# A change to a kernel

A Trainium2 kernel in raw Bass. Each change is traced through the code before it is run; then its result is given, and at the end why.

## The inputs

From the reference program:

~~~python
D_MODEL = 1024
BATCH = 1
SEQ = 2048
DEPTH = 1
D_MIX = D_MODEL
D_RET = D_MIX // 2
D_POOL = D_MIX - D_RET
RET_HEADS = 8
RET_HEAD_DIM = D_RET // RET_HEADS
RET_CHUNK = 128
ROPE_BASE = 10000.0
POOL_WINDOWS = (2, 4, 8, 16)
POOL_GROUPS = len(POOL_WINDOWS)
POOL_GROUP_DIM = D_POOL // POOL_GROUPS
D_IN_PROJ = 4 * D_RET + D_POOL
N_EXPERTS = 32
TOP_K = 4
D_EXPERT = D_MODEL
SWIGLU_LIMIT = 7.0
SWIGLU_ALPHA = 1.702
PLE_DIM = 256
NORM_EPS = 1e-5
GN_EPS = 1e-5
D_MIX_2 = D_MODEL
ATTN_WIDTH = D_MIX_2 // 2
SSM_WIDTH = D_MIX_2 - ATTN_WIDTH
QK_NOPE_DIM = 128
QK_ROPE_DIM = 64
V_HEAD_DIM = 128
N_ATTN_HEADS = ATTN_WIDTH // V_HEAD_DIM
Q_RANK = D_MODEL // 4
KV_RANK = D_MODEL // 8
ROPE_THETA = 10000.0
Q_BLOCK = 128
SSM_GROUP_CH = 16
SSM_GROUPS = SSM_WIDTH // SSM_GROUP_CH
SSM_STATE = 64
DT_MIN = 1e-3
DT_MAX = 1e-1
EPS = 1e-6
SPLITS = (Q_RANK, KV_RANK, QK_ROPE_DIM, ATTN_WIDTH, SSM_WIDTH, SSM_WIDTH)
D_IN = sum(SPLITS)
_drawn_inputs = setup_inputs
def setup_inputs(seed=0):
    out = dict(first_inputs(seed))
    for name, value in second_inputs(seed + 1).items():
        if name != "x":
            out[name + "_2"] = value
    return out
def setup_inputs(seed=0):
    import zlib
    import numpy as np
    out = dict(_drawn_inputs(seed))
    spreads = {}
    factors = {'expert_b_gate_up': 4.244,
     'expert_b_down': 3.424,
     'norm_ple_w': 37.163,
     's5_lam_re_2': 200.0,
     'b_glu_2': 8.0,
     's5_lam_im_2': 30.176,
     's5_log_dt_2': 31.552,
     's5_b_re_2': 41.736,
     's5_b_im_2': 42.016,
     's5_c_re_2': 41.368,
     's5_c_im_2': 41.968}
    for name, (base, spread) in spreads.items():
        noise = np.random.default_rng([zlib.crc32(name.encode()), seed]).standard_normal(out[name].shape)
        drawn = base * np.exp(spread * noise) if base else spread * noise
        out[name] = __import__('jax').numpy.asarray(drawn.astype(out[name].dtype))
    for name, factor in factors.items():
        out[name] = (out[name] * factor).astype(out[name].dtype)
    return out
~~~

## The kernel

This version passes the check below. Parts that the changes do not touch are left out, as marked.

~~~python
from contextlib import ExitStack
import math
import numpy as np
import concourse.bass as bass
from concourse import mybir
F32 = mybir.dt.float32
I32 = mybir.dt.int32
U32 = mybir.dt.uint32
ALU = mybir.AluOpType
ACT = mybir.ActivationFunctionType
AX = mybir.AxisListType.X
P = 128
SEQ, D = 2048, 1024
TILES = SEQ // P
KD = D // P
BANK = 512
# ... lines 17 to 20 left out
PROJ = 4 * D_RET + 512
# ... lines 22 to 30 left out
E, TOPK, CAP = 32, 4, SEQ
FF = 1024
# ... lines 33 to 37 left out
        self.eng, self.sem, self.base, self.n = eng, sem, 0, 0
    def start(self, base):
        self.base, self.n = base, 0
    def link(self, ins):
        self.n += 1
        ins.then_inc(self.sem, 1)
        self.eng.wait_ge(self.sem, self.base + self.n)
# ... lines 45 to 50 left out
def rsqrt(dve, ch, y, x, t, done=None):
    ch.link(dve.tensor_scalar(t.bitcast(I32), x.bitcast(I32), 1, None, ALU.logical_shift_right))
    ch.link(dve.tensor_scalar(y.bitcast(I32), t.bitcast(I32), -1.0, 1597463007.0, ALU.mult, ALU.add))
    for step in range(3):
        ch.link(dve.tensor_tensor(t, y, y, ALU.mult))
        ch.link(dve.scalar_tensor_tensor(t, t, -0.5, x, ALU.mult, ALU.mult))
        last = dve.scalar_tensor_tensor(y, t, 1.5, y, ALU.add, ALU.mult)
# ... lines 58 to 64 left out
    for part in (TWO_PI_HI, TWO_PI_MID, TWO_PI_LO):
# ... lines 66 to 71 left out
def mixer_phase(nc, I, S):
    with ExitStack() as ctx:
        sb = lambda name, shape, dt=F32: ctx.enter_context(nc.sbuf_tensor(name, shape, dt))
        pb = lambda name, w: ctx.enter_context(nc.psum_tensor(name, [P, w], F32))
        sem = lambda name: ctx.enter_context(nc.semaphore(name))
        w_in = sb("w_in_sb", [P, KD, PROJ])
# ... lines 78 to 88 left out
        before = sb("before", [P, P])
# ... lines 90 to 103 left out
        iota_e = sb("iota_e", [P, E])
        first_slot = sb("first_slot", [P, E])
# ... lines 106 to 148 left out
        slot = sb("slot", [P, E])
# ... lines 150 to 153 left out
        cnt = sb("cnt", [P, E])
        cnt_i = sb("cnt_i", [P, E], I32)
        cnt_e = sb("cnt_e", [P, E])
        zero_e = sb("zero_e", [P, E])
        zero_y = sb("zero_y", [P, P])
        ends = sb("ends", [P, E])
        which = w_in[:, 0, 0:TILES * TOPK * E].rearrange("p (n e) -> p n e", e=E)
# ... lines 161 to 165 left out
        Y = pb("Y", BANK)
# ... lines 167 to 173 left out
        ctx.callback(clear_semaphores, nc, dict(s))
        s.update({n: S["keep"].enter_context(nc.semaphore(n)) for n in ('scattered',)})
        block = ctx.enter_context(nc.Block())
# ... lines 177 to 183 stand in the diff
            def load_x(t, par):
                sp.dma_start(x_sb[:, par, :], x_t[bass.ds(t, 1)].squeeze(0)).then_inc(s["x_loaded"], 16)
            sp.dma_start(gain_mix[:, :], I["norm_mix_w"][0].rearrange("(k p) -> p k", p=P)).then_inc(s["loads"], 16)
            sp.dma_start(gain_out[:, 0:4], I["ret_gn_w"][0].rearrange("(k p) -> p k", p=P)).then_inc(s["loads"], 16)
            sp.dma_start(gain_out[:, 4:8], I["pool_scale"][0].rearrange("(k p) -> p k", p=P)).then_inc(s["loads"], 16)
            sp.dma_start(gain_moe[:, :], row(I["norm_moe_w"][0])).then_inc(s["loads"], 16)
            sp.dma_start(bias_rt[:, :], row(I["router_b"][0])).then_inc(s["loads"], 16)
# ... lines 191 to 193 left out
            sp.dma_start(S["tok_list"].rearrange("(p n) o -> p (n o)", p=P), zero_i[:, :]).then_inc(s["list_zeroed"], 16)
            for k in range(KD):
                sp.dma_start(w_in[:, k, :], I["w_in"][0, k * P:(k + 1) * P, :]).then_inc(s[f"w_in_rows{k}"], 16)
            sp.dma_start(w_rt[:, :, :], I["router_w"][0].rearrange("(k p) e -> p k e", p=P)).then_inc(s["weights"], 16)
            sp.dma_start(w_pool[:, :, :], I["pool_w"][0].rearrange("g c d -> c g d")).then_inc(s["weights"], 16)
            for k in range(KD):
                sp.dma_start(w_out[:, k, :], I["w_out"][0, k * P:(k + 1) * P, :]).then_inc(s["weights"], 16)
            sp.wait_ge(s["x_loaded"], 16)
            load_x(1, 1)
            def body(t, par, has_x):
                sp.wait_ge(s["h_done"], t + 1)
                sp.dma_start(h_t[bass.ds(t, 1)].squeeze(0), x_sb[:, par, :]).then_inc(s["h_stored"], 16)
                sp.wait_ge(s["hn_done"], t + 1)
                sp.dma_start(hn_t[bass.ds(t, 1)].squeeze(0), hn_sb[:, :]).then_inc(s["hn_stored"], 16)
                if has_x:
# ... lines 209 to 215 stand in the diff
                    body(i * 2 + (1 + u), (1 + u) % 2, True)
            for t in (13, 14, 15):
# ... lines 218 to 220 left out
            sp.wait_ge(s["y_zeroed"], 16 * TILES)
        @block.gpsimd
        def _(pool):
            ch = Chain(pool, s["pool_chain"])
            ch.link(pool.memset(zero_i, 0))
            pool.sem_inc(s["pool_setup"], 1)
# ... lines 227 to 247 left out
            def body(t):
                pool.wait_ge(s["pos_done"], t + 1)
                pool.sem_inc(s["slots_seen"], 1)
                for k in range(TOPK):
                    pool.indirect_dma_start(
                        S["tok_list"], bass.IndirectOffsetOnAxis(ap=pos_cur[:, k:k + 1], axis=0),
                        tok_cur[:, :], None).then_inc(s["scattered"], 16)
# ... lines 255 to 259 left out
        def _(act):
# ... lines 261 to 282 left out
            def body(t, par, has_prev, has_next):
# ... lines 284 to 297 left out
                act.activation(tanh_g[:, :], vgu[:, par, BANK:2 * BANK], ACT.Tanh,
                               scale=0.5).then_inc(s["tanh_done"], 1)
# ... lines 300 to 309 left out
                for n, done in enumerate(("h_half", "h_done")):
                    cols = slice(n * BANK, (n + 1) * BANK)
# ... lines 312 to 350 left out
        def _(dve):
# ... lines 352 to 390 left out
            def place(t, has_prev=True):
# ... lines 392 to 404 left out
                dve.tensor_scalar(S["gates"][:, bass.ds(t * TOPK, TOPK)], ex[:, :], exrec[:, :], None,
                                  ALU.mult).then_inc(s["pos_done"], 1)
            def body(t, par, has_prev, has_next):
# ... lines 408 to 437 left out
                both = state[:, :, :, :].rearrange("p a h2 e -> p a (h2 e)")
# ... lines 439 to 452 left out
                for n, done in enumerate(("h_half", "h_done")):
                    cols = slice(n * BANK, (n + 1) * BANK)
# ... lines 455 to 485 left out
            with dve.Fori(0, 6) as i:
# ... lines 487 to 489 left out
                assert ch.n == 2 * BODY_LINKS, ch.n
            ch.start(base + 6 * 2 * BODY_LINKS)
            body(14, 0, True, True)
# ... lines 493 to 509 stand in the diff
            shape = [P, TILES * TOPK, E]
            ch.link(dve.tensor_tensor(which, iota_e[:, :].unsqueeze(1).to_broadcast(shape),
                                      e_of.unsqueeze(2).to_broadcast(shape), ALU.is_equal))
            ch.link(dve.tensor_tensor(which, which, to_row[:, :].unsqueeze(1).to_broadcast(shape), ALU.mult))
# ... lines 514 to 516 left out
        def _(pe):
# ... lines 518 to 629 left out
                    body(i * 2 + (1 + u), (1 + u) % 2, True, True)
            body(15, 1, True, False)
# ... lines 632 to 638 stand in the diff
STAGES = 5
UNITS = [(c, k, k + 2) for c in range(GU_CHUNKS) for k in range(0, KD, 2)] + [
    (GU_CHUNKS, 0, 2), (GU_CHUNKS, 2, 4), (GU_CHUNKS + 1, 0, 2), (GU_CHUNKS + 1, 2, 4), (GU_CHUNKS, 4, 6),
# ... lines 642 to 648 stand in the diff
def split_product(pe, out, high, low, short, w_high, w_low, ks, first, last):
    for k in ks:
        pe.matmul(out, high(k), w_high(k), start=(k == first), stop=False)
        pe.matmul(out, low(k), w_high(k), start=False, stop=False)
        mm = pe.matmul(out, short(k), w_low(k), start=False, stop=(k == last))
    return mm
def expert_phase(nc, I, S):
    with ExitStack() as ctx:
        sb = lambda name, shape, dt=F32: ctx.enter_context(nc.sbuf_tensor(name, shape, dt))
        pb = lambda name, w: ctx.enter_context(nc.psum_tensor(name, [P, w], F32))
        sem = lambda name: ctx.enter_context(nc.semaphore(name))
        w_hi = sb("w_hi", [P, CHUNKS_W, KD, BANK], F32R)
        w_lo = sb("w_lo", [P, CHUNKS_W, KD, BANK], BF16)
        stage = sb("stage", [P, STAGES, KP, BANK])
        b_gu = sb("b_gu", [P, 2 * FF])
        b_d = sb("b_d", [P, D])
# ... lines 665 to 677 stand in the diff
        act_of = lambda c: acted[:, c * (BANK // 2):(c + 1) * (BANK // 2)]
        GU = [pb(f"GU{n}", BANK) for n in range(3)]
        GU.append(GU[0])
# ... lines 681 to 687 stand in the diff
        st_in = [sem(f"st_in{b}") for b in range(STAGES)]
        bg_in = [s[f"bg_in{c}"] for c in range(GU_CHUNKS)]
        ctx.enter_context(nc.allow_non_contiguous_dma(reason="a tile's token numbers, a word per partition"))
        s.update({f"st_in{b}": x for b, x in enumerate(st_in)})
# ... lines 692 to 803 stand in the diff
                bias(n, 0)
                high(n, 1)
                high(n, 2)
                act.wait_ge(s["gu_ps"], g * GU_CHUNKS + 2)
# ... lines 808 to 812 left out
                act.wait_ge(s["gu_ps"], g * GU_CHUNKS + 3)
# ... lines 814 to 818 left out
                act.wait_ge(s["gu_ps"], g * GU_CHUNKS + 4)
# ... lines 820 to 823 left out
                high(n, 9)
                high(n, 10)
                high(n, 11)
# ... lines 827 to 838 stand in the diff
            bias_down(0)
# ... lines 840 to 848 stand in the diff
        @block.vector
        def _(dve):
            ch = Chain(dve, s["dve_chain"])
            dve.sem_inc(s["gu_taken"], 1)
            dve.sem_inc(s["y_taken"], 1)
            def low(e, m):
                c, ks, staged = place(m)
                dve.wait_ge(s["hi_done"], e * N_UNITS + (m + 1))
                dve.tensor_tensor(w_lo[:, c, ks, :], staged, w_hi[:, c, ks, :], ALU.subtract).then_inc(s["lo_done"], 1)
            def x_low(g):
# ... lines 859 to 904 stand in the diff
                low(n, 1)
                low(n, 2)
                gates(e, g, 1)
# ... lines 908 to 922 left out
                low(n, 11)
                a_low(g, 2)
                low(n, 12)
# ... lines 926 to 939 stand in the diff
                pe.wait_ge(s["rows_in"], g * 16 + 16)
                for k in range(KD):
                    mm = pe.transpose(TX[:, k * P:(k + 1) * P], rows[:, k * P:(k + 1) * P], ident[:, :])
                mm.then_inc(s["xT_ps"], 1)
            def transpose_act(g, n):
                pe.wait_ge(s["acted_ready"], g * GU_CHUNKS + (2, 3, 4)[n])
# ... lines 946 to 963 stand in the diff
                        pe.wait_ge(s["x_ready"], g * 2 + 2)
# ... lines 965 to 975 stand in the diff
                down(0, 0)
                down(1, 0)
                pe.wait_ge(s["a_ready"], g * 6 + 4)
# ... lines 979 to 982 left out
                pe.wait_ge(s["a_ready"], g * 6 + 6)
                down(0, 2)
                down(1, 2).then_inc(s["y_ps"], 1)
# ... lines 986 to 993 stand in the diff
Z_KV, Z_KR, Z_GA = Q_RANK, Q_RANK + KV_RANK, Q_RANK + KV_RANK + ROPE_D
Z_U, Z_GS = Z_GA + ATTN_W, Z_GA + ATTN_W + SSM_W
Z_CHUNKS = [(c, min(c + BANK, Z_COLS)) for c in range(0, Z_COLS, BANK)]
# ... lines 997 to 999 left out
def inv_rms(dve, ch, y, total, t, count, eps, done=None):
# ... lines 1001 to 1003 left out
def combine_phase(nc, I, S):
    with ExitStack() as ctx:
        sb = lambda name, shape, dt=F32: ctx.enter_context(nc.sbuf_tensor(name, shape, dt))
        pb = lambda name, w: ctx.enter_context(nc.psum_tensor(name, [P, w], F32))
# ... lines 1008 to 1010 left out
        w_hi = sb("w_in2_hi", [P, KD, Z_COLS], F32R)
        w_lo = sb("w_in2_lo", [P, KD, Z_COLS], BF16)
# ... lines 1013 to 1045 left out
        def _(sp):
            def load(t, par):
                sp.dma_start(h[:, par, :], h_t[bass.ds(t, 1)].squeeze(0)).then_inc(s["h_loaded"], 16)
                sp.dma_start(p_sb[:, par, :], p_t[bass.ds(t, 1)].squeeze(0)).then_inc(s["h_loaded"], 16)
            def store(t, par, has_next):
                sp.wait_ge(s["x2_done"], t + 1)
                sp.dma_start(x2_t[bass.ds(t, 1)].squeeze(0), h[:, par, :]).then_inc(s["x2_stored"], 16)
                if has_next:
                    sp.wait_ge(s["sumsq_2"], t + 1)
                    sp.wait_ge(s["x2T_ps"], t + 1)
                    sp.wait_ge(s["x2_stored"], t * 16 + 16)
                    load(t + 2, par)
                sp.wait_ge(s["z_sb"], (t + 1) * len(Z_CHUNKS))
                if not is_step(t, 0):
                    sp.wait_ge(s["z_stored"], t * 16)
                sp.dma_start(z_t[bass.ds(t, 1)].squeeze(0), z_sb[:, par, :]).then_inc(s["z_stored"], 16)
# ... lines 1062 to 1085 left out
        def _(pool):
            ch = Chain(pool, s["pool_chain"])
            make_identity(pool, ch, ident[:, :], s["ident_ready"])
            def gather(t, par, has_prev):
                if has_prev:
                    pool.wait_ge(s["y_used"], t)
                    pool.sem_inc(s["y_seen"], 1)
                ch.link(pool.tensor_copy(slots[par][:, :], S["pos"][:, bass.ds(t * TOPK, TOPK)]))
                pool.sem_inc(s["y_seen"], 1)
                for k in range(TOPK):
                    pool.indirect_dma_start(y_rows[:, k, :], None, S["y"], bass.IndirectOffsetOnAxis(
                        ap=slots[par][:, k:k + 1], axis=0)).then_inc(s["y_in"], 16)
                pool.wait_ge(s["y_in"], t * (16 * TOPK) + 16 * TOPK)
                pool.sem_inc(s["y_seen"], 1)
# ... lines 1100 to 1107 left out
        def _(act):
# ... lines 1109 to 1124 left out
            def gate(t):
# ... lines 1126 to 1135 left out
            def copy_z(t, par, n, has_prev):
                lo, hi = Z_CHUNKS[n]
# ... lines 1138 to 1142 left out
                act.activation(z_sb[:, par, lo:hi], Z[n % 2][:, 0:hi - lo], ACT.Copy,
                               scale=rstd_2[:, par:par + 1]).then_inc(s["z_sb"], 1)
# ... lines 1145 to 1177 left out
        def _(dve):
# ... lines 1179 to 1185 left out
            def combine(t, par):
                dve.wait_ge(s["y_in"], t * (16 * TOPK) + 16 * TOPK)
                dve.wait_ge(s["h_loaded"], t * 32 + 32)
                for k in range(TOPK):
                    last = dve.scalar_tensor_tensor(h[:, par, :], y_rows[:, k, :], S["gates"][:, bass.ds(t * TOPK + k, 1)],
# ... lines 1191 to 1307 left out
        sb = lambda name, shape, dt=F32: ctx.enter_context(nc.sbuf_tensor(name, shape, dt))
# ... lines 1309 to 1376 left out
            def store(t, par):
                sp.wait_ge(s["o_done"], t + 1)
                sp.sem_inc(s["o_seen"], 1)
                if t > 0:
                    sp.wait_ge(s["o_stored"], t * 16)
                sp.dma_start(attn_t[t], o_sb[:, par, :]).then_inc(s["o_stored"], 16)
# ... lines 1383 to 1391 left out
            pool.sem_inc(s["bf_zeroed"], 1)
# ... lines 1393 to 1697 left out
    for part in (e, t):
# ... lines 1699 to 1702 left out
        sb = lambda name, shape, dt=F32: ctx.enter_context(nc.sbuf_tensor(name, shape, dt))
# ... lines 1704 to 2117 left out
def output_phase(nc, I, S):
    with ExitStack() as ctx:
        sb = lambda name, shape, dt=F32: ctx.enter_context(nc.sbuf_tensor(name, shape, dt))
# ... lines 2121 to 2123 left out
        w_in = sb("w_6", [P, KS * SSM_W + KD * D])
        w_hi = sb("w_6_hi", [P, KS * SSM_W + KD * D], F32R)
        w_lo = sb("w_6_lo", [P, KS * SSM_W + KD * D], BF16)
# ... lines 2127 to 2140 left out
        pre = sb("pre6", [P, SSM_W])
# ... lines 2142 to 2166 left out
        z_t, a_t, y_t, x_t, out_t = tiles(S["z"]), tiles(S["attn"]), tiles(S["ssm"]), tiles(S["x2"]), tiles(S["out"])
# ... lines 2168 to 2170 left out
            def load(t, par):
                tile = bass.ds(t, 1)
                sp.dma_start(y_in[:, par, :], y_t[tile].squeeze(0)).then_inc(s["in_loaded"], 16)
                sp.dma_start(a_in[:, par, :], a_t[tile].squeeze(0)).then_inc(s["in_loaded"], 16)
                sp.dma_start(g_in[:, par, 0, :], z_t[tile, :, Z_GA:Z_U].squeeze(0)).then_inc(s["in_loaded"], 16)
                sp.dma_start(g_in[:, par, 1, :], z_t[tile, :, Z_GS:Z_COLS].squeeze(0)).then_inc(s["in_loaded"], 16)
            def load_x(t, par):
                sp.dma_start(x2[:, par, :], x_t[bass.ds(t, 1)].squeeze(0)).then_inc(s["x_loaded"], 16)
            def store(t, par):
                sp.wait_ge(s["out_ready"], t + 1)
                sp.sem_inc(s["out_seen"], 1)
                if not is_step(t, 0):
                    sp.wait_ge(s["out_stored"], t * 16)
                sp.dma_start(out_t[bass.ds(t, 1)].squeeze(0), out[:, par, :]).then_inc(s["out_stored"], 16)
            def body(t, par):
                sp.wait_ge(s["in_loaded"], t * per_in + 2 * per_in)
                sp.sem_inc(s["out_seen"], 1)
                sp.wait_ge(s["cat_ready"], t + 1)
                load(t + 2, par)
                if not is_step(t, 0):
                    store(t - 1, 1 - par)
                    sp.wait_ge(s["x_loaded"], t * 16 + 16)
                    load_x(t + 1, 1 - par)
# ... lines 2194 to 2276 left out
        def _(dve):
# ... lines 2278 to 2289 left out
            def gates(t, par):
                dve.wait_ge(s["tanh_g_ready"], t + 1)
                dve.scalar_tensor_tensor(silu[:, par, :, :], tanh_g[:, :, :], 1.0, g_in[:, par, :, :],
                                         ALU.add, ALU.mult).then_inc(s["silu_ready"], 1)
# ... lines 2294 to 2302 left out
            def bias(t):
                dve.wait_ge(s["gl_ps"], t + 1)
                dve.tensor_tensor(pre[:, :], GL[:, :], b_glu[:, :], ALU.add).then_inc(s["pre_ready"], 1)
# ... lines 2306 to 2332 left out
            def body(t, par, has_prev, has_next, has_two, reused):
                low_gelu(t)
                if has_prev:
                    low_cat(t - 1)
                if has_two:
                    last_norm(t - 2, par, reused)
                bias(t)
                if is_step(t, 0):
                    low_weights()
                if has_next:
                    gelu_in(t + 1, 1 - par)
                unit(t)
                if has_next:
                    gelu_out(t + 1, 1 - par)
                    gates(t + 1, 1 - par)
                join(t, par, has_prev)
# ... lines 2349 to 2372 left out
        def _(pe):
            pe.wait_ge(s["ident_ready"], 1)
            def body(t, par, has_prev, has_this, reused):
# ... lines 2376 to 2393 left out
                if has_prev:
# ... lines 2395 to 2399 left out
                    for n in range(2):
                        cols = slice(n * BANK, (n + 1) * BANK)
# ... lines 2402 to 2413 left out
def two_blocks(nc, I, out):
    with ExitStack() as ctx:
        sb = lambda name, shape, dt: ctx.enter_context(nc.sbuf_tensor(name, shape, dt))
        dram = lambda name, shape, dt=F32: nc.dram_tensor(name, shape, dt, kind="Internal").ap()
        S = {
# ... lines 2419 to 2431 stand in the diff
            "ssm": dram("ssm", [SEQ, SSM_W]),
            "out": out[0],
# ... lines 2434 to 2455 left out
~~~

## The check

Each version is built for the chip and then run in the instruction-level simulator with its race detector on. The run must end, and the outputs must be finite and agree with the reference within bounds. A version can fail by a data race, a semaphore race, a deadlock, NaN or inf, wrong values, a read of memory that it has not written, or a refusal by the build. The simulator fills memory that was never written with NaN and refuses most reads of bytes that still belong to an earlier tile.

## Change 1, to the kernel above

~~~diff
--- before.py
+++ after.py
@@ -177,7 +177,7 @@
         x_t = I["x"][0].rearrange("(t p) d -> t p d", p=P)
         h_t = S["h1"].rearrange("(t p) d -> t p d", p=P)
         hn_t = S["hn"].rearrange("(t p) d -> t p d", p=P)
-        unused = S["y"][SEQ * TOPK:].rearrange("(t p r) (n c) -> t p (r n) c", p=P, r=2 * E // TILES, c=P)
+        unused = S["y"][SEQ * TOPK:].rearrange("(t p r) (n c) -> t p (r n) c", p=P, r=(Y_ROWS - SEQ * TOPK) // SEQ, c=P)
         row = lambda ap: ap.partition_broadcast(P)
         @block.sync
         def _(sp):
@@ -209,7 +209,7 @@
                     sp.wait_ge(s["h_stored"], t * 16 + 16)
                     load_x(t + 2, par)
                 sp.dma_start(unused[bass.ds(t, 1)].squeeze(0),
-                             zero_y[:, :].unsqueeze(1).to_broadcast([P, 2 * E // TILES * KD, P])).then_inc(s["y_zeroed"], 16)
+                             zero_y[:, :].unsqueeze(1).to_broadcast([P, (Y_ROWS - SEQ * TOPK) // SEQ * KD, P])).then_inc(s["y_zeroed"], 16)
             body(0, 0, True)
             with sp.Fori(0, 6) as i:
                 for u in range(2):
@@ -493,17 +493,46 @@
             body(15, 1, True, False)
             place(15)
             dve.wait_ge(s["totals_ps"], 1)
-            ch.link(dve.tensor_scalar(cnt_i[:, :], Y[:, 0:E], float(P - 1), None, ALU.add))
-            ch.link(dve.tensor_scalar(cnt_i[:, :], cnt_i[:, :], 7, None, ALU.arith_shift_right))
-            ch.link(dve.tensor_scalar(cnt[:, :], cnt_i[:, :], 2.0, None, ALU.max))
+            n_mid, is_long, upto, place, other, sorted_mid, cnt_t, ends_t = (w_in[:, 4, n * E:(n + 1) * E] for n in range(8))
+            sel, picked = (w_in[:, n, 0:E * E].rearrange("p (i e) -> p i e", e=E) for n in (2, 3))
+            row_of_e = lambda ap: ap.unsqueeze(1).to_broadcast([P, E, E])
+            row_of_i = lambda ap: ap.unsqueeze(2).to_broadcast([P, E, E])
+            ch.link(dve.tensor_scalar(cnt_i[:, :], Y[:, 0:E], float(HALF - 1 - 2 * P), None, ALU.add))
+            ch.link(dve.tensor_scalar(cnt_i[:, :], cnt_i[:, :], HALF.bit_length() - 1, None, ALU.arith_shift_right))
+            ch.link(dve.tensor_scalar(n_mid, cnt_i[:, :], 0.0, None, ALU.max))
+            ch.link(dve.tensor_scalar(is_long, n_mid, 1.0, None, ALU.min))
+            ch.link(dve.tensor_tensor_scan(upto, is_long, zero_e[:, :], 0.0, ALU.add, ALU.add))
+            n_long = upto[:, E - 1:E]
+            ch.link(dve.tensor_tensor(other, iota_e[:, :], upto, ALU.subtract))
+            ch.link(dve.tensor_scalar(other, other, n_long, None, ALU.add))
+            ch.link(dve.scalar_tensor_tensor(place, upto, -1.0, other, ALU.add, ALU.subtract))
+            ch.link(dve.tensor_tensor(place, place, is_long, ALU.mult))
+            ch.link(dve.tensor_tensor(place, place, other, ALU.add))
+            ch.link(dve.tensor_scalar(other, place, 0.0, float(E), ALU.is_equal, ALU.mult))
+            ch.link(dve.scalar_tensor_tensor(place, place, -1.0, other, ALU.add, ALU.add))
+            ch.link(dve.tensor_tensor(sel, row_of_i(iota_e[:, :]), row_of_e(place), ALU.is_equal))
+            ch.link(dve.tensor_tensor(picked, sel, row_of_e(iota_e[:, :]), ALU.mult))
+            ch.link(dve.tensor_reduce(other, picked, AX, ALU.add))
+            dve.tensor_copy(S["order"][:, :], other)
+            ch.link(dve.tensor_tensor(picked, sel, row_of_e(n_mid), ALU.mult))
+            ch.link(dve.tensor_reduce(sorted_mid, picked, AX, ALU.add))
+            ch.link(dve.tensor_scalar(sorted_mid[:, 0:1], sorted_mid[:, 0:1], 1.0, None, ALU.max))
+            ch.link(dve.tensor_scalar(sorted_mid[:, E - 1:E], sorted_mid[:, E - 1:E], 1.0, None, ALU.max))
+            dve.tensor_scalar(S["n_long"][:, :], n_long, 2.0, -1.0, ALU.max, ALU.add)
+            dve.tensor_copy(S["n_mid"][:, :], sorted_mid)
+            dve.tensor_scalar(cnt_t, sorted_mid, 2.0, None, ALU.add)
+            ch.link(dve.tensor_scalar(cnt[:, :], sorted_mid, 4.0, None, ALU.add))
+            dve.tensor_tensor_scan(ends_t, cnt_t, zero_e[:, :], 0.0, ALU.add, ALU.add)
             ch.link(dve.tensor_tensor_scan(ends[:, :], cnt[:, :], zero_e[:, :], 0.0, ALU.add, ALU.add))
             dve.memset(S["starts"][:, 0:1], 0)
-            dve.tensor_copy(S["starts"][:, 1:E + 1], ends[:, :])
-            dve.tensor_scalar(S["n_more"][:, :], cnt[:, :], -1.0, None, ALU.add)
-            dve.tensor_scalar(S["last"][:, :], ends[:, :], -1.0, None, ALU.add)
+            dve.memset(S["rows64"][:, 0:1], 0)
+            dve.tensor_copy(S["starts"][:, 1:E + 1], ends_t)
+            dve.tensor_copy(S["rows64"][:, 1:E + 1], ends[:, :])
             to_row, e_of, row_f = cnt_e, posf_all[0], posf_all[1]
-            ch.link(dve.tensor_tensor(to_row[:, :], ends[:, :], cnt[:, :], ALU.subtract))
-            ch.link(dve.scalar_tensor_tensor(to_row[:, :], to_row[:, :], float(P), first_slot[:, :], ALU.mult, ALU.subtract))
+            ch.link(dve.tensor_tensor(cnt[:, :], ends[:, :], cnt[:, :], ALU.subtract))
+            ch.link(dve.tensor_tensor(picked, sel, row_of_i(cnt[:, :]), ALU.mult))
+            ch.link(dve.tensor_reduce(to_row[:, :], picked.rearrange("p i e -> p e i"), AX, ALU.add))
+            ch.link(dve.scalar_tensor_tensor(to_row[:, :], to_row[:, :], float(HALF), first_slot[:, :], ALU.mult, ALU.subtract))
             ch.link(dve.tensor_scalar(e_of.bitcast(I32), S["pos"][:, :], CAP.bit_length() - 1, None, ALU.arith_shift_right))
             dve.tensor_copy(row_f, S["pos"][:, :])
             ch.link(dve.tensor_copy(e_of, e_of.bitcast(I32)))
@@ -632,7 +661,9 @@
             rank(15)
             pe.wait_ge(s["pos_done"], TILES)
             pe.matmul(Y[:, 0:E], ones[:, :], cum[:, :], start=True, stop=True).then_inc(s["totals_ps"], 1)
-MAX_TILES = SEQ * TOPK // P + 2 * E
+HALF = P // 2
+Y_ROWS = 2 * SEQ * TOPK
+MAX_TILES = 2 * E + (Y_ROWS - SEQ * TOPK) // HALF
 LIMIT, ALPHA = 7.0, 1.702
 GU_CHUNKS = 2 * FF // BANK
 CHUNKS_W = GU_CHUNKS + D // BANK
@@ -642,7 +673,6 @@
     (GU_CHUNKS + 1, 4, 6), (GU_CHUNKS, 6, 8), (GU_CHUNKS + 1, 6, 7), (GU_CHUNKS + 1, 7, 8)]
 N_UNITS = len(UNITS)
 KP = 2
-HEAD = 16
 A_PARTS = (slice(0, 4), slice(4, 6), slice(6, 8))
 F32R = mybir.dt.float32r
 BF16 = mybir.dt.bfloat16
@@ -665,13 +695,12 @@
         ident = sb("ident2", [P, P])
         ids = sb("ids", [P, 1], I32)
         rows = sb("rows", [P, D])
-        x_hi = sb("x_hi", [P, KD, P], F32R)
-        x_lo = sb("x_lo", [P, KD, P], F32R)
+        x_hl = sb("x_hl", [P, KD, 2, P], F32R)
+        x_hi, x_lo = (x_hl[:, :, n, :] for n in range(2))
         x_bf = sb("x_bf", [P, KD, P], BF16)
         pre = sb("pre", [P, BANK])
         acted = sb("acted", [P, FF])
-        a_hi = sb("a_hi", [P, KD, P], F32R)
-        a_lo = sb("a_lo", [P, KD, P], F32R)
+        a_hl = sb("a_hl", [P, KD, 2, P], F32R)
         a_bf = sb("a_bf", [P, KD, P], BF16)
         y_sb = acted
         gate, up = (pre[:, :].rearrange("p (j two) -> p j two", two=2)[:, :, n] for n in range(2))
@@ -681,7 +710,7 @@
         TX = pb("TX", 2 * BANK)
         TA = pb("TA", BANK)
         Y = pb("Y2", 2 * BANK)
-        names = """ident_ready rows_free ids_free ids_seen xT_ps x_hi_ready x_ready bg_in0 bg_in1 bg_in2
+        names = """ident_ready bf_zeroed rows_free ids_free ids_seen xT_ps x_hi_ready x_ready bg_in0 bg_in1 bg_in2
             bg_in3 bd_in hi_done lo_done gu_ps gu_taken gate_ready tanh_ready acted_ready aT_ps a_hi_ready a_ready y_ps y_taken
             y_stored y_seen dve_chain pool_chain""".split()
         s = {n: sem(n) for n in names}
@@ -692,112 +721,151 @@
         ctx.callback(clear_semaphores, nc, dict(s))
         s.update({n: S["keep"].enter_context(nc.semaphore(n)) for n in ("ids_in", "rows_in")})
         block = ctx.enter_context(nc.Block())
-        list_t = S["tok_list"].rearrange("(n p) o -> n p o", p=P)
-        y_t = S["y"].rearrange("(n p) d -> n p d", p=P)
-        CAP_T = CAP // P
-        def experts(eng, body, last):
-            def read(table, e, most):
-                return eng.value_load(S[table][0:1, bass.ds(e, 1)], min_val=0, max_val=most)
-            def before_last(e):
-                start = read("starts", e, MAX_TILES - 1)
-                with eng.Fori(0, read("n_more", e, CAP_T - 1)) as t:
-                    body(e, eng.snap(start + t, min_val=0, max_val=MAX_TILES - 1))
-            with eng.Fori(0, E - 1) as e:
-                before_last(e)
-                last(e, read("last", e, MAX_TILES - 1), e + 1)
-            before_last(E - 1)
-            last(E - 1, read("last", E - 1, MAX_TILES - 1), None)
+        most_mid = (CAP - 2 * P) // HALF
+        def read(eng, table, i, most):
+            return eng.value_load(S[table][0:1, bass.ds(i, 1)], min_val=0, max_val=most)
+        def experts(eng, first, mid, last):
+            def mids(i):
+                start, n = read(eng, "starts", i, MAX_TILES - 2), read(eng, "n_mid", i, most_mid)
+                with eng.Fori(0, n) as t:
+                    mid(i, t, eng.snap(start + t + 1, min_val=0, max_val=MAX_TILES - 1))
+            def change(i):
+                start, n = read(eng, "starts", i, MAX_TILES - 2), read(eng, "n_mid", i, most_mid)
+                last(i, eng.snap(start + n + 1, min_val=0, max_val=MAX_TILES - 1), i + 1)
+                first(i + 1, read(eng, "starts", i + 1, MAX_TILES - 2))
+            n_long = read(eng, "n_long", 0, E - 2)
+            first(0, 0)
+            with eng.Fori(0, n_long) as i:
+                mids(i)
+                change(i)
+            with eng.Fori(n_long, E - 1) as i:
+                change(i)
+            mids(E - 1)
+            start, n = read(eng, "starts", E - 1, MAX_TILES - 2), read(eng, "n_mid", E - 1, most_mid)
+            last(E - 1, eng.snap(start + n + 1, min_val=0, max_val=MAX_TILES - 1), None)
         def place(m):
             c, k0, k1 = UNITS[m]
             return c, slice(k0, k1), stage[:, m % STAGES, 0:k1 - k0, :]
+        def turned(ks):
+            return TA[:, ks.start % 4 * P:((ks.stop - 1) % 4 + 1) * P].rearrange("p (k c) -> p k c", c=P)
         @block.sync
         def _(sp):
-            def load(e, m):
+            def load(m, e):
                 c, ks, staged = place(m)
                 name, col = ("expert_w_gate_up", c) if c < GU_CHUNKS else ("expert_w_down", c - GU_CHUNKS)
                 w = I[name][0, bass.ds(e, 1), ks.start * P:ks.stop * P, col * BANK:(col + 1) * BANK].squeeze(0)
                 sp.dma_start(staged, w.rearrange("(k p) n -> p k n", p=P)).then_inc(st_in[m % STAGES], 16)
+            e = read(sp, "order", 0, E - 1)
             for m in range(N_UNITS):
                 if m >= STAGES:
                     sp.wait_ge(s["lo_done"], m - STAGES + 1)
-                load(0, m)
-            with sp.Fori(1, E) as e:
+                load(m, e)
+            with sp.Fori(1, E) as i:
+                e = read(sp, "order", i, E - 1)
                 for m in range(N_UNITS):
-                    sp.wait_ge(s["lo_done"], e * N_UNITS + (m - STAGES + 1))
-                    load(e, m)
+                    sp.wait_ge(s["lo_done"], i * N_UNITS + (m - STAGES + 1))
+                    load(m, e)
         @block.gpsimd
         def _(pool):
             ch = Chain(pool, s["pool_chain"])
             make_identity(pool, ch, ident[:, :], s["ident_ready"])
-            def gather(slot, g):
-                pool.dma_start(ids[:, :], list_t[bass.ds(slot, 1)].squeeze(0)).then_inc(s["ids_in"], 16)
+            def gather(slot, g, n):
+                for h in range(2):
+                    pool.dma_start(ids[h * HALF:(h + 1) * HALF, :],
+                                   S["tok_list"][bass.ds(slot + h * (n - HALF), HALF)]).then_inc(s["ids_in"], 16)
                 pool.wait_ge(s["xT_ps"], g + 1)
                 pool.sem_inc(s["rows_free"], 1)
-                pool.wait_ge(s["ids_in"], g * 16 + 16)
+                pool.wait_ge(s["ids_in"], g * 32 + 32)
                 pool.sem_inc(s["ids_seen"], 1)
                 pool.indirect_dma_start(rows[:, :], None, S["hn"],
                                         bass.IndirectOffsetOnAxis(ap=ids[:, :], axis=0)).then_inc(s["rows_in"], 16)
                 pool.wait_ge(s["rows_in"], g * 16 + 16)
                 pool.sem_inc(s["ids_free"], 1)
-            def read(table, e, most):
-                return pool.value_load(S[table][0:1, bass.ds(e, 1)], min_val=0, max_val=most)
-            def rest(e):
-                start = read("starts", e, MAX_TILES - 1)
-                with pool.Fori(0, read("n_more", e, CAP_T - 1)) as t:
-                    gather(e * CAP_T + t + 1, pool.snap(start + t + 1, min_val=0, max_val=MAX_TILES - 1))
-            gather(0, 0)
-            with pool.Fori(0, E - 1) as e:
-                rest(e)
-                gather(e * CAP_T + CAP_T, read("starts", e + 1, MAX_TILES - 1))
-            rest(E - 1)
-            total = pool.value_load(S["starts"][0:1, E:E + 1], min_val=0, max_val=MAX_TILES)
-            gather(0, total)
+            def slot_of(i, more):
+                e = read(pool, "order", i, E - 1)
+                return nc.s_assert_within(pool.snap(e * CAP + more), 0, E * CAP - P,
+                                          skip_runtime_bounds_check_because="an expert has CAP places in the list")
+            def first(i, g):
+                gather(slot_of(i, 0), g, P)
+            def mid(i, t, g):
+                gather(slot_of(i, t * HALF + P), g, HALF)
+            def last(i, g, after):
+                gather(slot_of(i, read(pool, "n_mid", i, most_mid) * HALF + P), g, P)
+            experts(pool, first, mid, last)
+            gather(0, read(pool, "starts", E, MAX_TILES), P)
         @block.scalar
         def _(act):
-            def bias(e, c):
+            def bias(i, c):
+                e = read(act, "order", i, E - 1)
                 cols = slice(c * BANK, (c + 1) * BANK)
                 b = I["expert_b_gate_up"][0, bass.ds(e, 1), cols].squeeze(0)
                 act.dma_start(b_gu[:, cols], b.partition_broadcast(P)).then_inc(bg_in[c], 16)
-            def bias_down(e):
+            def bias_down(i):
+                e = read(act, "order", i, E - 1)
                 b = I["expert_b_down"][0, bass.ds(e, 1)].squeeze(0)
                 act.dma_start(b_d[:, :], b.partition_broadcast(P)).then_inc(s["bd_in"], 16)
             def high(e, m):
                 c, ks, staged = place(m)
                 act.wait_ge(st_in[m % STAGES], (e * (N_UNITS // STAGES) + (m // STAGES + 1)) * 16)
                 act.activation(w_hi[:, c, ks, :], staged, ACT.Copy).then_inc(s["hi_done"], 1)
-            def tanh_of(g, c):
+            def tanh_of(g, c, n=P):
                 act.wait_ge(s["gate_ready"], g * GU_CHUNKS + (c + 1))
                 if c == 0:
                     act.wait_ge(s["y_stored"], g * 16 + 16)
-                act.activation(act_of(c), gate, ACT.Tanh, scale=ALPHA / 2).then_inc(s["tanh_ready"], 1)
+                act.activation(act_of(c)[0:n], gate[0:n], ACT.Tanh, scale=ALPHA / 2).then_inc(s["tanh_ready"], 1)
             def x_high(g):
                 act.wait_ge(s["xT_ps"], g + 2)
                 act.activation(x_hi[:, :, :], TX[:, :], ACT.Copy).then_inc(s["x_hi_ready"], 1)
                 act.wait_ge(s["x_hi_ready"], g + 1)
                 act.activation(x_bf[:, :, :], x_hi[:, :, :], ACT.Copy).then_inc(s["x_ready"], 1)
-            def a_high(g, n):
+            def a_high(g, n, rows=P):
                 ks = A_PARTS[n]
-                cols = slice(ks.start % 4 * P, ((ks.stop - 1) % 4 + 1) * P)
                 act.wait_ge(s["aT_ps"], g * 3 + (n + 1))
-                act.activation(a_hi[:, ks, :], TA[:, cols], ACT.Copy, scale=0.5).then_inc(s["a_hi_ready"], 1)
+                act.activation(a_hl[:, ks, 0, P - rows:P], turned(ks)[:, :, 0:rows], ACT.Copy, scale=0.5).then_inc(s["a_hi_ready"], 1)
                 act.wait_ge(s["a_hi_ready"], g * 3 + (n + 1))
-                act.activation(a_bf[:, ks, :], a_hi[:, ks, :], ACT.Copy).then_inc(s["a_ready"], 1)
-            def store(g):
+                act.activation(a_bf[:, ks, 0:rows], a_hl[:, ks, 0, P - rows:P], ACT.Copy).then_inc(s["a_ready"], 1)
+            def store(i, g, more, n):
                 act.wait_ge(s["y_taken"], g + 2)
-                tile = nc.s_assert_within(g, 0, MAX_TILES - 1, skip_runtime_bounds_check_because="the counts sum to MAX_TILES at most")
-                act.dma_start(y_t[bass.ds(tile, 1)].squeeze(0), y_sb[:, :]).then_inc(s["y_stored"], 16)
-            def body(e, g):
-                for c in range(3):
-                    tanh_of(g, c)
+                row = nc.s_assert_within(act.snap(read(act, "rows64", i, Y_ROWS // HALF) * HALF + more), 0, Y_ROWS - P,
+                                         skip_runtime_bounds_check_because="the tables' rows end at Y_ROWS")
+                act.dma_start(S["y"][bass.ds(row, n)], y_sb[0:n, :]).then_inc(s["y_stored"], 16)
+            def first(i, g):
+                high(i, 16)
+                high(i, 17)
+                tanh_of(g, 0)
+                high(i, 18)
+                high(i, 19)
+                tanh_of(g, 1)
+                high(i, 20)
+                high(i, 21)
+                tanh_of(g, 2)
+                high(i, 22)
                 a_high(g, 0)
+                high(i, 23)
                 tanh_of(g, 3)
                 a_high(g, 1)
+                high(i, 24)
                 a_high(g, 2)
                 x_high(g + 1)
-                store(g)
-            def last(e, g, n):
+                store(i, g, 0, P)
+            def plain(g, n):
+                for c in range(3):
+                    tanh_of(g, c, n)
+                a_high(g, 0, n)
+                tanh_of(g, 3, n)
+                a_high(g, 1, n)
+                a_high(g, 2, n)
+                x_high(g + 1)
+            def mid(i, t, g):
+                plain(g, HALF)
+                store(i, g, t * HALF + P, HALF)
+            def store_last(i, g):
+                store(i, g, read(act, "n_mid", i, most_mid) * HALF + P, P)
+            def last(i, g, n):
                 if n is None:
-                    return body(e, g)
+                    plain(g, P)
+                    store_last(i, g)
+                    return
                 act.wait_ge(s["gu_ps"], g * GU_CHUNKS + 1)
                 high(n, 0)
                 tanh_of(g, 0)
@@ -827,12 +895,10 @@
                 a_high(g, 2)
                 high(n, 12)
                 x_high(g + 1)
-                for m in range(13, HEAD):
+                for m in (13, 14, 15):
                     high(n, m)
-                store(g)
+                store_last(i, g)
                 bias_down(n)
-                for m in range(HEAD, N_UNITS):
-                    high(n, m)
             act.sem_inc(s["y_stored"], 16)
             for c in range(GU_CHUNKS):
                 bias(0, c)
@@ -840,9 +906,9 @@
             for m in range(2):
                 high(0, m)
             x_high(0)
-            for m in range(2, N_UNITS):
+            for m in range(2, 16):
                 high(0, m)
-            experts(act, body, last)
+            experts(act, first, mid, last)
             total = act.value_load(S["starts"][0:1, E:E + 1], min_val=0, max_val=MAX_TILES)
             act.wait_ge(s["y_stored"], total * 16 + 16)
             act.sem_inc(s["y_seen"], 1)
@@ -859,46 +925,87 @@
                 dve.wait_ge(s["x_hi_ready"], g + 1)
                 dve.tensor_tensor(x_lo[:, :, :], TX[:, :].rearrange("p (k c) -> p k c", c=P), x_hi[:, :, :],
                                   ALU.subtract).then_inc(s["x_ready"], 1)
-            def a_low(g, n):
+            def a_low(g, n, rows=P):
                 ks = A_PARTS[n]
-                cols = slice(ks.start % 4 * P, ((ks.stop - 1) % 4 + 1) * P)
                 dve.wait_ge(s["a_hi_ready"], g * 3 + (n + 1))
-                dve.scalar_tensor_tensor(a_lo[:, ks, :], TA[:, cols].rearrange("p (k c) -> p k c", c=P),
-                                         0.5, a_hi[:, ks, :], ALU.mult, ALU.subtract).then_inc(s["a_ready"], 1)
-            def gates(e, g, c):
+                dve.scalar_tensor_tensor(a_hl[:, ks, 1, 0:rows], turned(ks)[:, :, 0:rows], 0.5, a_hl[:, ks, 0, P - rows:P],
+                                         ALU.mult, ALU.subtract).then_inc(s["a_ready"], 1)
+            def gates(e, g, c, n=P):
                 if c == 0:
                     ch.start(g * EXPERT_LINKS)
                 if c > 0:
                     dve.wait_ge(s["acted_ready"], g * GU_CHUNKS + c)
                 dve.wait_ge(bg_in[c], e * 16 + 16)
                 dve.wait_ge(s["gu_ps"], g * GU_CHUNKS + (c + 1))
-                ch.link(dve.tensor_tensor(pre[:, :], GU[c][:, :], b_gu[:, c * BANK:(c + 1) * BANK], ALU.add))
-                dve.tensor_scalar(gate, gate, LIMIT, None, ALU.min).then_inc(s["gate_ready"], 1)
-                ch.link(dve.tensor_scalar(up, up, LIMIT, -LIMIT, ALU.min, ALU.max))
+                cols = slice(c * BANK, (c + 1) * BANK)
+                if n == P:
+                    ch.link(dve.tensor_tensor(pre[:, :], GU[c][:, :], b_gu[:, cols], ALU.add))
+                else:
+                    ch.link(dve.tensor_tensor(pre[0:n, :], GU[c][n:P, :], b_gu[n:P, cols], ALU.add))
+                    ch.link(dve.tensor_tensor(pre[0:n, :], GU[c][0:n, :], pre[0:n, :], ALU.add))
+                dve.tensor_scalar(gate[0:n], gate[0:n], LIMIT, None, ALU.min).then_inc(s["gate_ready"], 1)
+                ch.link(dve.tensor_scalar(up[0:n], up[0:n], LIMIT, -LIMIT, ALU.min, ALU.max))
                 dve.sem_inc(s["gu_taken"], 1)
-            def swiglu(e, g, c):
+            def swiglu(e, g, c, n=P):
                 dve.wait_ge(s["tanh_ready"], g * GU_CHUNKS + (c + 1))
-                ch.link(dve.scalar_tensor_tensor(gate, act_of(c), 1.0, gate, ALU.add, ALU.mult))
-                dve.scalar_tensor_tensor(act_of(c), up, 1.0, gate, ALU.add, ALU.mult).then_inc(s["acted_ready"], 1)
-            def take_y(e, g):
-                assert ch.n == EXPERT_LINKS, ch.n
+                ch.link(dve.scalar_tensor_tensor(gate[0:n], act_of(c)[0:n], 1.0, gate[0:n], ALU.add, ALU.mult))
+                dve.scalar_tensor_tensor(act_of(c)[0:n], up[0:n], 1.0, gate[0:n], ALU.add, ALU.mult).then_inc(s["acted_ready"], 1)
+            def take_y(e, g, n=P):
+                assert ch.n == (3 * GU_CHUNKS if n == P else EXPERT_LINKS - 1), ch.n
+                if n == P:
+                    dve.sem_inc(s["dve_chain"], EXPERT_LINKS - ch.n)
                 dve.wait_ge(s["bd_in"], e * 16 + 16)
                 dve.wait_ge(s["y_ps"], g + 1)
-                dve.tensor_tensor(y_sb[:, :], Y[:, :], b_d[:, :], ALU.add).then_inc(s["y_taken"], 1)
-            def body(e, g):
-                for c in range(3):
-                    gates(e, g, c)
-                    swiglu(e, g, c)
+                if n < P:
+                    ch.link(dve.tensor_tensor(y_sb[0:n, :], Y[n:P, :], b_d[n:P, :], ALU.add))
+                    dve.tensor_tensor(y_sb[0:n, :], Y[0:n, :], y_sb[0:n, :], ALU.add).then_inc(s["y_taken"], 1)
+                else:
+                    dve.tensor_tensor(y_sb[:, :], Y[:, :], b_d[:, :], ALU.add).then_inc(s["y_taken"], 1)
+            def first(i, g):
+                low(i, 14)
+                low(i, 15)
+                low(i, 16)
+                gates(i, g, 0)
+                low(i, 17)
+                swiglu(i, g, 0)
+                low(i, 18)
+                gates(i, g, 1)
+                low(i, 19)
+                swiglu(i, g, 1)
+                low(i, 20)
+                gates(i, g, 2)
+                low(i, 21)
+                swiglu(i, g, 2)
                 a_low(g, 0)
-                gates(e, g, 3)
-                swiglu(e, g, 3)
+                low(i, 22)
+                gates(i, g, 3)
+                low(i, 23)
+                swiglu(i, g, 3)
                 a_low(g, 1)
+                low(i, 24)
                 a_low(g, 2)
                 x_low(g + 1)
-                take_y(e, g)
+                take_y(i, g)
+            def plain(e, g, n):
+                for c in range(3):
+                    gates(e, g, c, n)
+                    swiglu(e, g, c, n)
+                a_low(g, 0, n)
+                gates(e, g, 3, n)
+                swiglu(e, g, 3, n)
+                a_low(g, 1, n)
+                a_low(g, 2, n)
+                x_low(g + 1)
+                take_y(e, g, n)
+            def mid(i, t, g):
+                dve.wait_ge(s["x_ready"], g * 2 + 2)
+                dve.memset(x_bf[:, :, HALF:P], 0.0)
+                dve.memset(a_bf[:, :, HALF:P], 0.0).then_inc(s["bf_zeroed"], 1)
+                dve.wait_ge(s["bf_zeroed"], g + 1)
+                plain(i, g, HALF)
             def last(e, g, n):
                 if n is None:
-                    return body(e, g)
+                    return plain(e, g, P)
                 gates(e, g, 0)
                 low(n, 0)
                 swiglu(e, g, 0)
@@ -926,14 +1033,12 @@
                 x_low(g + 1)
                 low(n, 13)
                 take_y(e, g)
-                for m in range(14, N_UNITS):
-                    low(n, m)
             for m in range(2):
                 low(0, m)
             x_low(0)
-            for m in range(2, N_UNITS):
+            for m in range(2, 14):
                 low(0, m)
-            experts(dve, body, last)
+            experts(dve, first, mid, last)
         @block.tensor
         def _(pe):
             def transpose_rows(g):
@@ -946,18 +1051,24 @@
                 for k in range(A_PARTS[n].start, A_PARTS[n].stop):
                     mm = pe.transpose(TA[:, k % 4 * P:(k % 4 + 1) * P], acted[:, k * P:(k + 1) * P], ident[:, :])
                 mm.then_inc(s["aT_ps"], 1)
-            def product(out, parts, c, ks):
-                hi, lo, bf = parts
-                return split_product(pe, out, lambda k: hi[:, k, :], lambda k: lo[:, k, :], lambda k: bf[:, k, :],
-                                     lambda k: w_hi[:, c, k, :], lambda k: w_lo[:, c, k, :], ks, 0, KD - 1)
-            def body(e, g):
+            def product(out, hl, bf, c, ks, n):
+                if n == P:
+                    return split_product(pe, out, lambda k: hl[:, k, 0, :], lambda k: hl[:, k, 1, :], lambda k: bf[:, k, :],
+                                         lambda k: w_hi[:, c, k, :], lambda k: w_lo[:, c, k, :], ks, 0, KD - 1)
+                for k in ks:
+                    both = hl[:, k, :, :].rearrange("p h c -> p (h c)")[:, n:n + P]
+                    pe.matmul(out, both, w_hi[:, c, k, :], start=(k == 0), stop=False)
+                for k in ks:
+                    mm = pe.matmul(out, bf[:, k, :], w_lo[:, c, k, :], start=False, stop=(k == KD - 1))
+                return mm
+            def tile(i, g, n=P, new=False):
                 def weights(m):
-                    pe.wait_ge(s["lo_done"], e * N_UNITS + (m + 1))
-                def down(n, part):
+                    if new:
+                        pe.wait_ge(s["lo_done"], i * N_UNITS + (m + 1))
+                def down(d, part):
                     ks = A_PARTS[part]
-                    weights(max(m for m in range(N_UNITS) if UNITS[m][0] == GU_CHUNKS + n and UNITS[m][2] <= ks.stop))
-                    return product(Y[:, n * BANK:(n + 1) * BANK], (a_hi, a_lo, a_bf), GU_CHUNKS + n, range(ks.start, ks.stop))
-                x_parts = (x_hi, x_lo, x_bf)
+                    weights(max(m for m in range(N_UNITS) if UNITS[m][0] == GU_CHUNKS + d and UNITS[m][2] <= ks.stop))
+                    return product(Y[:, d * BANK:(d + 1) * BANK], a_hl, a_bf, GU_CHUNKS + d, range(ks.start, ks.stop), n)
                 for c in range(GU_CHUNKS):
                     weights(4 * c + 3)
                     if c == 0:
@@ -965,11 +1076,11 @@
                     if c in (0, GU_CHUNKS - 1):
                         pe.wait_ge(s["gu_taken"], g * GU_CHUNKS + (1 if c == 0 else 2))
                     if c == GU_CHUNKS - 1:
-                        product(GU[c][:, :], x_parts, c, range(KD // 2))
+                        product(GU[c][:, :], x_hl, x_bf, c, range(KD // 2), n)
                         transpose_act(g, 0)
-                        product(GU[c][:, :], x_parts, c, range(KD // 2, KD)).then_inc(s["gu_ps"], 1)
+                        product(GU[c][:, :], x_hl, x_bf, c, range(KD // 2, KD), n).then_inc(s["gu_ps"], 1)
                     else:
-                        product(GU[c][:, :], x_parts, c, range(KD)).then_inc(s["gu_ps"], 1)
+                        product(GU[c][:, :], x_hl, x_bf, c, range(KD), n).then_inc(s["gu_ps"], 1)
                 pe.wait_ge(s["a_ready"], g * 6 + 2)
                 transpose_act(g, 1)
                 pe.wait_ge(s["y_taken"], g + 1)
@@ -986,8 +1097,8 @@
             pe.sem_inc(s["xT_ps"], 1)
             pe.wait_ge(s["ident_ready"], 1)
             transpose_rows(0)
-            experts(pe, body, lambda e, g, n: body(e, g))
-EXPERT_LINKS = 3 * GU_CHUNKS
+            experts(pe, lambda i, g: tile(i, g, new=True), lambda i, t, g: tile(i, g, HALF), lambda i, g, after: tile(i, g))
+EXPERT_LINKS = 4 * GU_CHUNKS + 1
 PLE = 256
 Q_RANK, KV_RANK, ROPE_D, ATTN_W, SSM_W = 256, 128, 64, 512, 512
 Z_COLS = Q_RANK + KV_RANK + ROPE_D + ATTN_W + 2 * SSM_W
@@ -2419,13 +2530,15 @@
             "keep": ctx,
             "pos": sb("pos", [P, TILES * TOPK], I32),
             "gates": sb("gates", [P, TILES * TOPK], F32),
+            "order": sb("order", [P, E], I32),
             "starts": sb("starts", [P, E + 1], I32),
-            "n_more": sb("n_more", [P, E], I32),
-            "last": sb("last", [P, E], I32),
+            "rows64": sb("rows64", [P, E + 1], I32),
+            "n_mid": sb("n_mid", [P, E], I32),
+            "n_long": sb("n_long", [P, 1], I32),
             "h1": dram("h1", [SEQ, D]),
             "hn": dram("hn", [SEQ, D]),
             "tok_list": dram("tok_list", [E * CAP, 1], I32),
-            "y": dram("expert_rows", [MAX_TILES * P, D]),
+            "y": dram("expert_rows", [Y_ROWS, D]),
             "x2": dram("x2", [SEQ, D]),
             "z": dram("z", [SEQ, Z_COLS]),
             "attn": dram("attn", [SEQ, ATTN_W]),
~~~

### Trace

1. Hunks in order.
- `unused` and its zeroing DMA use `(Y_ROWS - SEQ * TOPK) // SEQ` rows per partition.
- The mixer's DVE tail builds `order`, `n_mid`, `n_long`, `starts` and `rows64` in scratch slices of `w_in`.
- Constants `HALF` and `Y_ROWS` are new, `MAX_TILES` is redefined, and `HEAD` goes.
- `x_hl` and `a_hl` replace the separate hi and lo buffers.
- Semaphore `bf_zeroed` is added.
- `experts` now runs first, mid and last tiles.
- The sync queue loads weights through `order`. Pool gathers through two id DMAs. ACT and DVE spread a new expert's units over its first tile.
- PE has `product` with a 64-row form, and `tile`.
- `EXPERT_LINKS` becomes 17, and the `S` tables change.

2. The zeroed region: Y_ROWS is 16384 and SEQ*TOPK is 8192, so r = 8192/2048 = 4. The pattern (t p r) needs 16*128*4 = 8192 rows, which matches. The broadcast has 4*8 = 32 blocks of 128 columns, equal to (r n) = 4*8. The shapes agree.

3. The mixer tables. Does `place` as a variable break the helper `place(t)`? The last call `place(15)` precedes the assignment, so the name is free by then. `n_mid` is (count + 63 - 256) >> 6 with a floor of 0, that is, the half tiles beyond 256 rows. A count of 300 gives 107 >> 6 = 1, and the capacity 128 + 64 + 128 = 320 covers it. Long experts get place `upto - 1`, short ones n_long + e - upto. Then place 0 becomes 31 and all others drop by one, which is a permutation. Longs therefore occupy positions 0..n_long-2 and 31.

4. `sorted_mid[:, 0:1]` is raised to at least 1, and so is position 31. `n_long` becomes max(n, 2) - 1, so it is at least 1. Whatever the data, `with eng.Fori(0, n_long) as i: mids(i)` runs for i = 0 and its inner loop runs at least once. Mid tiles are therefore certain. The first has start = 0, t = 0, g = 0 + 0 + 1 = 1.

5. Rows of y: `rows64` steps by n_mid + 4 per position. The long experts' mids take at most their counts less 193 each, plus two forced ones, so 32*256 plus the mids stays under 16384. `starts` steps by n_mid + 2, matching one first, n_mid mids and one last. `to_row` picks the start for expert e through `sel`, times 64, less its first slot. The numbering agrees.

6. Half-tile layout. `gather` with n = 64 reads the same 64 ids into both halves of `ids`. `both` takes columns 64..191 of [hi 128 | lo 128]: hi of tokens 0..63 (upper copy), then lo of tokens 0..63. PSUM rows 0..63 hold hi*w_hi and rows 64..127 hold lo*w_hi. `bf` with its upper 64 columns zero adds the w_lo term to rows 0..63 only. DVE adds the two halves, first `GU[c][n:P]` with `b_gu[n:P]`, both starting at partition 64, then two inputs starting at 0. Each pair shares a start quadrant. The one SBUF and one PSUM input are legal. The arithmetic is right if the zeroes are in place.

7. Link counts: a half tile has 4 chunks with two links for pre, one for up, one for swiglu, giving 16, and `take_y` adds one: 17. The assert wants EXPERT_LINKS - 1 = 16 before it. A full tile has 12 and increments by 5. Both end at 17 per tile.

8. Who orders the zeroing of `x_bf` against PE? DVE's `mid` waits `x_ready >= 2g + 2`, then runs `dve.memset(x_bf[:, :, HALF:P], 0.0)`. PE's tile waits the same `x_ready >= 2g + 2` and then `gu_taken >= 4g + 1`. For g = 1 these are 4 and 5. `x_ready` reaches 4 from ACT's copy and DVE's `x_low(1)`, both issued in tile 0. `gu_taken` is 1 at the start and 5 after tile 0's four `gates`. `weights` waits only if `new`, which is false here. So PE may enter chunk 0 of tile 1 and run `pe.matmul(out, bf[:, k, :], w_lo...)` with all 128 columns of `x_bf`.

9. Does any other wait close that? `bf_zeroed` is waited only by DVE itself. No PE line names it, and PE's earlier `y_taken` wait in tile 0 is satisfied before tile 0's `take_y`. The memset comes after `take_y(0)` on DVE, whose completion PE does not wait for until the Y product of tile 1. The engines have independent instruction streams joined only by semaphores, as the Trainium skill's architecture overview says. Hence PE's read of `x_bf[:, k, 64:128]` and DVE's write of the same bytes are unordered: a data race on every schedule, and stale columns if PE is first.

10. Is `a_bf` zeroing safe? The preceding tile's `take_y` waited `y_ps >= g`, so the old reads are over. PE's later reads follow `a_ready`, whose DVE increments come after the `bf_zeroed` wait. That one is ordered.

11. The `bf_zeroed` count itself: only `mid` increments it, by 1. At g = 1 the wait is `>= g + 1` = 2, while the count is 1. The `first` tile adds nothing, and the name is new in this phase, so left-out old lines cannot supply it. DVE therefore stops for ever at its first mid tile, before `gates(1, 0)`. This is a second certain fault.

12. Which is met first? PE needs nothing from DVE after that wait in order to read `x_bf` in chunk 0 of tile 1. The two conflicting accesses both occur, the memset before the wait and PE's read within chunk 0. They happen while other engines still progress, whereas the hang is declared only once everything stops. The race is reported earlier if the detector judges by ordering rather than by overlap in time.

13. Weighing: the mixer tables, row numbering and half-tile arithmetic hold. Two faults are certain, the unordered `x_bf` memset against PE and the `bf_zeroed` wait with too few increments. The forecast is that the race detector stops the run at the first mid tile, with the hang behind it.

Verdict before the run: it fails with a data race (chance of passing: 2 in 100).

### Result

The version failed with a data race.

~~~text
RaceCondition: Single-core race (core 0)
WRITE(x_bf) without proper synchronization with prior op READ(x_bf) which is PE instruction #2274, but this WRITE is only synchronized with PE instructions through #2249.
Prior Instruction I-6518 :  PE Matmult out=[dt.float32@GU1_set:[[512, 128], [1, 512]]] in=[dt.bfloat16@w_lo_set+4096:[[24576, 128], [1, 512]], dt.bfloat16@x_bf_set:[[1024, 128], [1, 128]]] start_tensor_calc=False stop_tensor_calc=False tile_size=(128, 128) tile_position=(0, 0) 
Current Instruction I-5051 : DVE Memset wait:S[x_ready]>=R[DVE_tmp_5048] out=[dt.uint32@x_bf_set+32:[[512, 128], [64, 8], [1, 32]]] mode=Const constant=0 
~~~

## Trying a fix

Steps 8 and 9 found this race: the message's DVE memset of x_bf+32 and PE's GU1 read, #2274, 25 matmuls past the covered #2249. A repair needs a PE wait on bf_zeroed and, for step 11's missing counts, one increment per full tile, placed in take_y.

~~~diff
--- before.py
+++ after.py
@@ -955,4 +955,5 @@
                 if n == P:
                     dve.sem_inc(s["dve_chain"], EXPERT_LINKS - ch.n)
+                    dve.sem_inc(s["bf_zeroed"], 1)
                 dve.wait_ge(s["bd_in"], e * 16 + 16)
                 dve.wait_ge(s["y_ps"], g + 1)
@@ -1074,4 +1075,6 @@
                     if c == 0:
                         pe.wait_ge(s["x_ready"], g * 2 + 2)
+                        if n < P:
+                            pe.wait_ge(s["bf_zeroed"], g + 1)
                     if c in (0, GU_CHUNKS - 1):
                         pe.wait_ge(s["gu_taken"], g * GU_CHUNKS + (1 if c == 0 else 2))
~~~

Every tile now adds one to bf_zeroed, so the count before tile g is g and a half tile's memset makes it g + 1. PE reads neither bf buffer of a half tile before that. The memset needs only x_ready and the earlier tile's take_y, so no cycle of waits arises. All increments come from DVE in order, which keeps the counts safe. What remains is a fault in half tiles that no run has reached yet. Chance of passing: 80 in 100.

The patched version passed the check.

The run confirms the wait and the count together; neither hunk was tested alone, and the patched version was not run on a chip. "What remains is a fault in half tiles" is not borne out: the check found none. The patch cures the race and keeps the half tiles. It orders a little more than it must: the wait also holds chunk 0's high matmuls, which read `x_hl` and not `x_bf`. By the code a wait before the second loop of `product`'s half-tile form would be enough.

## Why change 1 failed

The rule is from the Trainium skill's architecture overview: engines run their own streams and only semaphores order them. Before the change `x_bf` was written by ACT alone, and PE's `x_ready` wait covered that write; it cannot cover a later DVE write. A chip could be harmed: a half tile's upper columns of `x_bf` hold copies of its tokens, so an early read adds the low-weight term into rows 64..127 as well.

The trace in hindsight. The forecast was right. Steps 8 and 9 decided it: equal `x_ready` waits at 4 for g = 1, `gu_taken` already 5, and no PE wait on `bf_zeroed`. Step 9's argument holds for chunks 0 to 2; chunk 3's `gu_taken` wait needs `gates(g, 0)`, which follows the memset on DVE.

The race was reported before the hang, as step 12 expected. The second fault, step 11's count of 1 against a wait for 2 at g = 1, follows from the code but no run showed it alone. The patched version keeps the DVE wait and gives each full tile an increment in `take_y`, so the count there is 2. Step 10's ordering of `a_bf` therefore stays, and the new PE wait orders it as well.

To carry over. When a change makes one engine write part of an operand that another engine then reads, look for a wait on the reading engine that cannot pass before the write is done, through the write's own increment or one ordered after it; an earlier wait that both engines share orders nothing between them. Count a new per-tile semaphore over every kind of tile, not just the kind that increments it.
